# A change to a kernel

A Trainium2 kernel in Tile. Each change is traced through the code before it is run; then its result is given, and at the end why.

## The inputs

From the reference program:

~~~python
D_MODEL = 1024
BATCH = 1
SEQ = 256
DEPTH = 2
CHUNK = 64
Q_BLOCK = 128
P_DIM = 256
MLA_HEADS = 8
MLA_NOPE = 64
MLA_ROPE = 32
MLA_V = 64
Q_LORA = 256
KV_LORA = 256
ROPE_BASE = 10000.0
SB_HEADS = 8
SB_DIM = 64
FOX_HEADS = 16
FOX_DIM = 64
D_FF = ((-(-8 * D_MODEL // 3)) + 255) // 256 * 256
DEEPNORM_ALPHA = (2.0 * DEPTH) ** 0.25
DEEPNORM_BETA = (8.0 * DEPTH) ** -0.25
N_EVEN = (DEPTH + 1) // 2
N_ODD = DEPTH // 2
IN_A = Q_LORA + KV_LORA + MLA_ROPE
IN_B = 3 * SB_HEADS * SB_DIM
IN_C = 3 * FOX_HEADS * FOX_DIM + FOX_HEADS
MIX_A = MLA_HEADS * MLA_V + SB_HEADS * SB_DIM
MIX_C = FOX_HEADS * FOX_DIM
DEPTH_2 = 1
D_MIX = D_MODEL
RET_HEADS = 4
RET_DK = 128
RET_DV = 128
RET_CHUNK = 128
NSA_HEADS = 8
NSA_KV_GROUPS = 2
NSA_HPG = NSA_HEADS // NSA_KV_GROUPS
NSA_DH = 64
CMP_LEN = 32
CMP_STRIDE = 16
CMP_HID = 256
SEL_BLOCK = 64
SEL_TOPN = 16
WINDOW = 512
FORCED_SCORE = 1e9
ROPE_THETA = 10000.0
PEER_HEADS = 8
PEER_NKEYS = 128
PEER_TOPK = 16
PEER_DQ = 256
def setup_inputs(seed=0):
    out = dict(first_inputs(seed))
    for name, value in second_inputs(seed + 1).items():
        if name != "x":
            out[name + "_2"] = value
    return out
def setup_inputs(seed=0):
    import zlib
    import numpy as np
    out = dict(_drawn_inputs(seed))
    spreads = {}
    factors = {'a_q_norm': 8.0,
     'a_kv_norm': 8.0,
     'ple_b_gate': 8.0,
     'b_ada_2': 3.448,
     'g_norm_mix_2': 8.0,
     'pe_cmp_k_2': 8.0,
     'pe_cmp_v_2': 8.0,
     'w_cmp_k1_2': 3.569,
     'b_cmp_k1_2': 8.0,
     'w_cmp_k2_2': 3.546,
     'b_cmp_v1_2': 40.966,
     'g_norm_ffn_2': 7.647,
     'g_norm_final_2': 7.789}
    for name, (base, spread) in spreads.items():
        noise = np.random.default_rng([zlib.crc32(name.encode()), seed]).standard_normal(out[name].shape)
        drawn = base * np.exp(spread * noise) if base else spread * noise
        out[name] = __import__('jax').numpy.asarray(drawn.astype(out[name].dtype))
    for name, factor in factors.items():
        out[name] = (out[name] * factor).astype(out[name].dtype)
    return out
~~~

## The kernel

This version passes the check below. Parts that the changes do not touch are left out, as marked.

~~~python
import math
from contextlib import ExitStack
import numpy as np
import concourse.bass as bass
import concourse.tile as tile
from concourse import mybir
from concourse.ap import dram_disjoint_views
F32 = mybir.dt.float32
F32R = mybir.dt.float32r
BF = mybir.dt.bfloat16
U32 = mybir.dt.uint32
I32 = mybir.dt.int32
AF = mybir.ActivationFunctionType
ALU = mybir.AluOpType
AX = mybir.AxisListType
PSUM = bass.MemoryType.PSUM
DRAM = bass.MemoryType.DRAM
NEG = -1e30
# ... lines 19 to 25 stand in the diff
DFF = 2816
NF = DFF // 128
W2C = [4, 4, 4, 4, 4, 2]
A_GROUPS = [352, 352, 352]
C_GROUPS = [400, 384, 256]
M_GROUPS = [384, 408, 512, 512, 512, 512, 512]
VEC = {}
_n = 0
for _k, _w in (("ln1g0", 8), ("ln1b0", 8), ("ln2g0", 8), ("ln2b0", 8), ("ln1g1", 8), ("ln1b1", 8),
               ("ln2g1", 8), ("ln2b1", 8), ("qn", 2), ("kvn", 2), ("gmix", 8), ("gffn", 8),
               ("bada", 48), ("c", 8), ("pek", 16), ("pev", 16)):
    VEC[_k] = (_n, _w)
    _n += _w
NVEC = _n
ROWS = ["ln1g0", "ln1b0", "ln2g0", "ln2b0", "pleb0", "ln1g1", "ln1b1", "ln2g1", "ln2b1", "pleb1",
        "bga1", "bga2", "gfin", "misc"]
CON = {}
CON_W = {}
for _c, _items in (("conP", (("ident", 128), ("ones", 128), ("iota", 128))),
                   ("con0", (("chunk", 128), ("pastT", 128), ("past01", 128), ("negtri", 128), ("mlatab", 256),
                             ("mlac", 64), ("mlas", 64))),
                   ("con1", (("causal", 128), ("cumu", 256), ("foxab", 4))),
                   ("conM", (("causal2", 128), ("retc", 256), ("rets", 256), ("nsac", 128), ("nsas", 128),
                             ("dmat", 1024), ("cmask", 32), ("csel", 8), ("cblk", 512), ("fold", 32)))):
    _n = 0
    for _k, _w in _items:
        CON[_k] = (_c, _n, _w)
        _n += _w
    CON_W[_c] = _n
def constants():
    f = np.float32
    out = {c: np.zeros((128, n), f) for c, n in CON_W.items()}
    def put(k, a):
        c, o, w = CON[k]
        a = np.asarray(a, f)
        out[c][:a.shape[0], o:o + w] = a.reshape(a.shape[0], w)
    i = np.arange(128)
    put("ident", np.eye(128))
    put("ones", np.ones((128, 128)))
    for k in ("causal", "causal2"):
        put(k, np.where(i[None, :] <= i[:, None], 0.0, NEG))
    put("chunk", np.where(i[None, :] // 64 <= i[:, None] // 64, 0.0, NEG))
    past = i[:, None] < i[None, :]
    put("pastT", np.where(past, 0.0, NEG))
    put("past01", past)
    put("negtri", -(i[:, None] >= i[None, :]).astype(f))
    put("cumu", np.arange(128)[:, None] <= np.arange(256)[None, :])
    def rope(dim):
        inv = (1.0 / (f(10000.0) ** (np.arange(0, dim, 2, dtype=f) / f(dim)))).astype(f)
        ang = (np.arange(256, dtype=f)[:, None] * inv[None, :]).astype(f)
        return np.cos(ang), np.sin(ang)
    def tok(a):
        return a.reshape(2, 128, -1).transpose(1, 0, 2)
    c, s = rope(32)
    put("mlac", tok(np.concatenate([c, c], 1)))
    put("mlas", tok(np.concatenate([-s, s], 1)))
    put("mlatab", np.concatenate([np.ones((64, 256)), c.T, c.T, -s.T, s.T], 0))
    c, s = rope(128)
    put("retc", tok(np.concatenate([c, c], 1)))
    put("rets", tok(np.concatenate([-s, s], 1)))
    c, s = rope(64)
    put("nsac", tok(np.concatenate([c, c], 1)))
    put("nsas", tok(np.concatenate([-s, s], 1)))
    dm = np.zeros((128, 4, 256))
    d = np.arange(256)[None, :] - np.arange(128)[:, None]
    for h in range(4):
        lg = np.log1p(-(2.0 ** (-5.0 - h)))
        dm[:, h] = np.where(d >= 0, np.exp(np.where(d >= 0, d, 0) * lg), 0.0) * 128.0 ** -0.5
    put("dmat", dm)
    put("iota", np.broadcast_to(i, (128, 128)))
    ab = np.zeros((32, 4))
    ab[0::2] = [0.0, 1.0, -8.0, 0.0]
    ab[1::2] = [8.0, 0.0, 0.0, 1.0]
    put("foxab", ab)
    t = np.arange(256).reshape(2, 128).T
    n = np.arange(16)
    cm = np.where((16 * n + 31 <= t[:, :, None]) & (n < 15), 0.0, NEG)
    put("cmask", cm)
    put("fold", i[:, None] % 32 == np.arange(32)[None, :])
    put("csel", i[:, None] // 16 == np.arange(8)[None, :])
# ... lines 106 to 124 left out
def prep(z):
# ... lines 126 to 157 left out
    for l in range(2):
# ... lines 159 to 162 left out
        for h in range(2):
            k = 0
            for i, n in enumerate(W2C):
# ... lines 166 to 178 left out
    for i, a in enumerate([np.concatenate([kc, ks, kw], 1), np.concatenate([vc, vs, vw, gt.reshape(D, 24)], 1), nq, rq, rk, rv, rg]):
# ... lines 180 to 191 left out
    o["up"] = np.ascontiguousarray(z["peer_up_2"][0])
# ... lines 193 to 199 left out
        for nm in ("ln1", "ln2"):
# ... lines 201 to 213 left out
        for nm in ("ln1", "ln2"):
# ... lines 215 to 227 left out
def build(tc, nc, I, out, dbg=None):
    P = 128
    es = ExitStack()
    cp = es.enter_context(tc.tile_pool(name="cp", bufs=1))
    wp = es.enter_context(tc.tile_pool(name="wp", bufs=1))
    xp = es.enter_context(tc.tile_pool(name="xp", bufs=2))
# ... lines 234 to 237 left out
    def nm(s):
        cnt[0] += 1
        return f"{s}_{cnt[0]}"
    def acc():
        return ps.tile([P, 512], F32, tag="acc", name=nm("acc"))
    def mt():
        return ps.tile([P, 512], F32, tag="mt", name=nm("mt"))
# ... lines 245 to 259 left out
    ga = cp.tile([P, 2, D], F32, name="ga")
# ... lines 261 to 265 left out
    def load(src, n, part, lo_eng=None, before=None, behind=None):
# ... lines 267 to 274 left out
        for o in range(0, n, part):
            hi = wp.tile([P, 1024], F32R, tag="wh", name=nm("wh"), bufs=4)
            lo = wp.tile([P, 1024], F32R, tag="wl", name=nm("wl"), bufs=4)
            eng = dve if lo_eng is None else lo_eng[(o // part) % len(lo_eng)]
            i = act.copy(hi[:, :part], r[:, o:o + part])
            j = eng.tensor_sub(lo[:, :part], r[:, o:o + part], hi[:, :part].bitcast(F32))
# ... lines 281 to 290 left out
    class Ordered:
        def __init__(self, eng, on):
            self.eng, self.on, self.last = eng, on, None
        def __getattr__(self, name):
            f = getattr(self.eng, name)
            def issue(*args, **kw):
                inst = f(*args, **kw)
                if self.on:
                    after(inst, self.last)
                self.last = inst
# ... lines 301 to 312 left out
    def mm3(o, lh, ll, rh, rl, first, last):
        mm(o, lh, rh, start=first, stop=False)
        mm(o, lh, rl, start=False, stop=False)
        mm(o, ll, rh, start=False, stop=last)
# ... lines 317 to 320 left out
        if dbg is not None and key in dbg:
# ... lines 322 to 330 left out
    def csl(half):
        return slice(half * 512, (half + 1) * 512)
# ... lines 333 to 337 left out
    def token_major(T, srcs, widths_kc, n, cb, K=8, hook=None, tail=0, before=None, lo_eng=None, behind=None,
                    between=None):
        banks = [acc(), acc()]
        last = []
        k = 0
        for src, kc in zip(srcs, widths_kc):
            for h, l in load(src, kc * n, 2 * n, lo_eng, None if k else before, behind):
                for kk in range(2):
# ... lines 346 to 348 left out
                    if k >= K - tail:
                        last.append((k, h[:, s], l[:, s]))
# ... lines 351 to 354 left out
        for tt in range(2):
            if tt and between:
                between()
            for k, h, l in last:
# ... lines 359 to 375 left out
        after(act.activation(r, var, AF.Sqrt, bias=eps, scale=scale), prev)
        dve.reciprocal(r, r)
        return r
    def transposed(src, g=None, b=None, between=None):
        T = T_tiles(range(4))
        ms = [mt().rearrange("p (k t) -> p k t", k=2) for _ in range(4)]
        for tt in range(2):
# ... lines 383 to 387 left out
        if g is None:
            for j in range(4):
                T["last"] = put_hl(*T[j], ms[j])
            return T
        for j0 in (0, 2):
# ... lines 393 to 404 left out
            for j, t in zip((j0, j0 + 1), ts):
                if j:
                    T["last"] = put_hl(*T[j], t)
        return T
    def halves_T(src, g=None, b=None):
        T = T_tiles(range(4))
        ms = []
        def half(tt):
            if not ms:
                ms.extend(mt().rearrange("p (k t) -> p k t", k=2) for _ in range(4))
# ... lines 415 to 417 left out
            for j in range(4):
# ... lines 419 to 430 left out
                T["last", tt] = T["last"] = put_hl(h, l, t)
# ... lines 432 to 435 left out
    def layer_norm(r, grow, brow, between=None):
        parts = (slice(0, 384), slice(384, 768))
        rest = slice(768, D)
        for tt in range(2):
            st = sp.tile([P, 2, 6], F32, tag="st", name=nm("st"), bufs=2)
            mv = sp.tile([P, 3], F32, tag="mv", name=nm("mv"))
            for hh in range(2):
                dve.bn_stats(st[:, hh], r[:, tt, csl(hh)])
# ... lines 444 to 458 left out
        for half in range(2):
# ... lines 460 to 463 left out
    def new_x():
        return xp.tile([P, 2, D], F32, tag="x", name=nm("x"))
    def residual(x, r):
        def cb(tt, half, b):
            dve.scalar_tensor_tensor(r[:, tt, csl(half)], x[:, tt, csl(half)], ROOT2, b, op0=ALU.mult, op1=ALU.add)
        return cb
    def logits(q, k, mask, rows=128):
        banks = [mt(), mt()]
# ... lines 472 to 487 left out
    def transposeP(pt):
        outs = []
        for j in range(2):
            m = mt()
# ... lines 492 to 527 left out
    def act_set(i, prev=None):
        prev = prev or act.last
# ... lines 530 to 559 left out
    def ada_sum(g, a):
        br = row("bga1" if g == 2 else "bga2") if g in (2, 5) else None
        for hh in range(2):
            m = acc()
            if br is not None:
                mm(m, C("ones"), a[:, csl(hh)], start=True, stop=True)
                ada["adds"].append((ga[:, g // 3, csl(hh)], m, br[:, csl(hh)]))
# ... lines 567 to 573 left out
    def square_sum(x, tt, half):
        sq = sp.tile([P, 512], BF, tag="sqd", name=nm("sqd"), bufs=1)
        act.activation(sq, x[:, tt, csl(half)], AF.Square, accum_out=sqs[:, tt, half:half + 1])
    def rms_rows(x, xn, tt):
# ... lines 578 to 580 left out
        rooted = act.last
        i = dve.tensor_scalar(xn[:, tt, csl(0)], x[:, tt, csl(0)], rs, None, op0=ALU.mult)
        act.activation(xn[:, tt, csl(1)], x[:, tt, csl(1)], AF.Copy, scale=rs)
# ... lines 584 to 592 left out
    def ple_proj(half):
        (h, lo), (wh, wl) = ple["x"], ple["w"]
        for tt in range(2):
            b = acc()
            for k in range(2):
                mm3(b, h[:, k, tsl(tt)], lo[:, k, tsl(tt)], wh[:, csl(k)], wl[:, csl(k)], k == 0, k == 1)
            after(act.copy(ple["out"][:, tt, csl(half)], b), normed[0])
    def ffn_ple(x, l, ada_ids, gb):
        with tc.tile_pool(name=f"ff{l}", bufs=1) as fp:
# ... lines 602 to 605 left out
            ada["gate"] = T["last"]
# ... lines 607 to 619 left out
            r = new_x()
# ... lines 621 to 636 left out
            r2 = new_x()
            mark = ple["mark"] = {}
            def cbp(tt, half, b):
                t = fp.tile([P, 512], F32, tag="plet", name=nm("plet"), bufs=2)
                mark["b", tt] = dve.tensor_add(t, b, br[:, csl(half)])
# ... lines 642 to 644 left out
                dve.tensor_mul(t, t, pr[:, tt, csl(half)])
                mark["x", tt] = dve.tensor_add(r2[:, tt, csl(half)], t, r[:, tt, csl(half)])
# ... lines 647 to 652 left out
            halves(T, f"pg_{l}", cbp, between=lambda: half_T(1),
                   behind=[(None, normed[2])] * 2 + [(None, T["last", 0])] * 2)
# ... lines 655 to 662 left out
    x = new_x()
    identb = cp.tile([P, P], BF, name="identb")
    sc = cp.tile([P, 8], F32, name="sc")
    def load_x_T(j):
        s = csl(j)
# ... lines 668 to 676 left out
    with tc.tile_pool(name="a0", bufs=1) as hp:
# ... lines 678 to 689 left out
        with tc.tile_pool(name="a0p", bufs=1) as pp0:
# ... lines 691 to 717 left out
            def small_T(xn, g, tag):
                m = mt().rearrange("p (k t) -> p k t", k=2)
# ... lines 720 to 742 left out
            mkr = mt()
# ... lines 744 to 767 left out
        with tc.tile_pool(name="a0a", bufs=2) as ap:
# ... lines 769 to 783 left out
            def sb_z(m, j, a, last):
                q, k = QK[j][a * 64:(a + 1) * 64, 0], QK[j][a * 64:(a + 1) * 64, 1]
                mm(m[:, 0:256], k[:, 0:128], q, start=True, stop=last)
                mm(m[:, 256:384], k[:, 128:256], q[:, 128:256], start=last, stop=last)
            def sb_soft(j):
                SBS[j] = []
                ms = [mt(), mt()]
# ... lines 791 to 803 left out
            def sb_att(j):
                ATT[j] = []
                for a in range(2):
                    s = SBS[j][a]
                    m2 = mt()
# ... lines 809 to 835 left out
            r = new_x()
# ... lines 837 to 844 left out
    with tc.tile_pool(name="a1", bufs=1) as hp:
# ... lines 846 to 868 left out
        def rest_T():
            ada_sum(*ada["late"].pop(0))
            half_T(1)
            ada_adds(T["last"])
# ... lines 873 to 875 left out
        m = mt()[:32]
# ... lines 877 to 913 left out
        r = new_x()
# ... lines 915 to 926 left out
    def make(eng, first=None):
# ... lines 928 to 935 left out
        after(eng.tensor_sub(lo, r, hi.bitcast(F32)), first)
# ... lines 937 to 940 left out
    with tc.tile_pool(name="a2", bufs=1) as hp:
# ... lines 942 to 949 left out
        def rope_tm(b, nh, d, cc, s_):
            A = hp.tile([P, 512], F32, tag="ropeA", name=nm("rA"), bufs=2)[:, :nh * d].rearrange("p (h d) -> p h d", h=nh)
# ... lines 952 to 954 left out
            dve.tensor_mul(A, bv, cc[:, None, :].to_broadcast([P, nh, d]))
            dve.tensor_mul(Bt[:, :, :hd], bv[:, :, hd:], s_[:, None, :hd].to_broadcast([P, nh, hd]))
            dve.tensor_mul(Bt[:, :, hd:], bv[:, :, :hd], s_[:, None, hd:].to_broadcast([P, nh, hd]))
            return A, Bt
# ... lines 959 to 966 left out
        def cbm0(tt, b):
            A, Bt = rope_tm(b, 6, 64, ctab("nsac", tt), ctab("nsas", tt))
            for d in range(2):
                pool_.tensor_add(kvc[:, 0, tt, :, d], A[:, 0:2], Bt[:, 0:2])
            pool_.tensor_add(ksw[:, tt].rearrange("p a (g d) -> p (a g) d", g=2), A[:, 2:6], Bt[:, 2:6])
# ... lines 972 to 976 left out
        def cbm2(tt, b):
            A, Bt = rope_tm(b, 8, 64, ctab("nsac", tt), ctab("nsas", tt))
            pool_.tensor_add(nqr[:, tt].rearrange("p (h d) -> p h d", h=8), A, Bt)
        def cbm3(tt, b):
            act.activation(sg[:, tt], b, AF.Silu)
        def cbrope(dst):
            def f(tt, b):
                A, Bt = rope_tm(b, 4, 128, ctab("retc", tt), ctab("rets", tt))
                pool_.tensor_add(dst[:, tt].rearrange("p (h d) -> p h d", h=4), A, Bt)
# ... lines 986 to 988 left out
        def tr4(dst, srcs):
            m = mt()
            for i, s in enumerate(srcs):
# ... lines 992 to 1000 left out
        def blocks(n):
            c2 = hp.tile([P, 2, 256], F32, tag="c2", name=nm("c2"))
            m = mt().rearrange("p (g t) -> p g t", g=2)
# ... lines 1004 to 1023 left out
        def hidden_sum(n):
            four = hp.tile([P, 256], F32, tag="hid4", name=nm("hid4"))
            act.copy(four, HID[n])
            b = mt()[:32, :256]
# ... lines 1028 to 1033 left out
        def compressed_T(n):
            hid = HID[n]
            hidT = hp.tile([P, 2, 128], F32, tag="hidT", name=nm("hidT"))
            m = mt()
# ... lines 1038 to 1043 left out
        def compressed(n):
# ... lines 1045 to 1047 left out
            m = mt()
# ... lines 1049 to 1063 left out
        def cmp_logits(tt):
            m = mt()[:, :128]
# ... lines 1066 to 1083 left out
        def cmp_T():
            m = mt()
# ... lines 1086 to 1104 left out
        py = []
# ... lines 1106 to 1111 left out
        def ret_scores(h_):
            m = mt()
# ... lines 1114 to 1141 left out
        def ret_out(y):
            oT.update(T_tiles((2, 3)))
            for j2 in range(2):
                m = mt()
# ... lines 1146 to 1173 left out
            return f
        def first():
            compressed(1)
            PT = transposeP(PS.pop(0))
            cmp_logits(0)
            cmp_logits(1)
            nsa_logits(1)
            nsa_pv(0, PT)
        group8(T, "m_g3", 512, cbrope(rqk[0]), hook={1: lambda: (compressed(0), compressed_T(1)), 2: first, 6: step(1, cmp_T)})
        group8(T, "m_g4", 512, cbrope(rqk[1]), hook={2: step(2), 4: lambda: ret_T(0), 6: step(3)})
        group8(T, "m_g5", 512, cbv, hook={2: step(4), 4: lambda: ret_T(1), 6: step(5)})
        def scores(*hs):
            return lambda: [ret_scores(h) for h in hs]
        group8(T, "m_g6", 512, cbm3, hook={2: scores(0, 1), 4: step(6), 6: scores(2, 3)})
        py += [acc(), acc()]
        for h_ in range(4):
            ret_pv(h_)
        y = ret_norm()
        step(7)()
        xm = new_x()
        act_set(3)
        def cbo(tt, half, b):
            t = hp.tile([P, 512], F32, tag="ropeA", name=nm("mo"), bufs=2)
            mark["b", tt] = dve.tensor_mul(t, b, ga[:, 0, csl(half)])
            mark["x", tt] = dve.tensor_add(xm[:, tt, csl(half)], t, x[:, tt, csl(half)])
            square_sum(xm, tt, half)
            if half:
                mark["n", tt], _ = rms_rows(xm, x, tt)
        halves(oT, "m_out", cbo, hook={4: lambda: ret_out(y)})
    dump("x4", xm)
    for first in (mark["x", 0], mark["n", 0]):
        make(dve, first)
    T = transposed(x, am[:, 1], modT[:, 2], between=lambda: ada_sum(5, last_ada[0]))
    ada_adds(T["last"])
    x = xm
    pp = es.enter_context(tc.tile_pool(name="pp", bufs=1))
    NE, NA = 64, 24
    cnt_b = []
    store = {}
    nxt = [0]
    spare = []
    def block(n=512):
        return pp.tile([P, 516], F32, tag="A", name=nm("A"), bufs=NA)[:, :n]
    def quarters(A):
        return A.rearrange("p (q w) -> p q w", q=4)[:, :, 0:128]
    def keep(e, home=None):
        if NA0 <= e < NB0:
            store[e] = home if home is not None else block(516)
            return quarters(store[e])
        store[e] = home[:, 0:512] if home is not None else spare.pop(0) if spare else block()
        return store[e].rearrange("p (q w) -> p q w", q=4)
    def feed(eng, lag):
        while order and freed and freed[0] <= now[0] - lag:
            freed.pop(0)
            make(eng)
    def down_steps():
        A, b = keep(TURN[nxt[0]]), acc()
        nxt[0] += 1
        for a in range(2):
            h, l = made.pop(0)
            for k in range(8):
                xh, xl = T[k // 2]
                mm3(b[:, a * 256:(a + 1) * 256], h[:, tsl(k)], l[:, tsl(k)], xh[:, k % 2], xl[:, k % 2], k == 0, k == 7)
                if k == 7:
                    freed.append(now[0])
                    if a:
                        act.activation(A, b.rearrange("p (q w) -> p q w", q=4), AF.Gelu_apprx_tanh)
                yield
    run = [None, 0]
    def fill(n, eng, lag):
        now[0] += 1
        feed(eng, lag)
        for _ in range(n):
            if run[1] == 0:
                if nxt[0] == NST:
                    return
                run[:] = [down_steps(), 16]
            next(run[0])
            run[1] -= 1
    def more_down(w=None):
# ... lines 1254 to 1260 stand in the diff
    with tc.tile_pool(name="rp", bufs=1) as rp:
        sk = [block() for _ in range(4)]
        for i, s in enumerate(sk):
            nc.sync.dma_start(s, I["sk"][:, csl(i)])
        idx = rp.tile([P, 2, 16, 8, 4], BF, name="idxf")
        vals = block().rearrange("p (a h s k) -> p a h s k", a=2, h=8, s=2)
        tv = rp.tile([P, 8, 16], F32, name="tv")
        tj = rp.tile([P, 8, 16], U32, name="tj")
        iu = block().bitcast(U32).rearrange("p (a h s k) -> p a h s k", a=2, h=8, s=2)
        slotw = rp.tile([P, P], F32, name="slotw")
        slotb = rp.tile([P, 2, P, 4], BF, name="slotb")
        slotp = rp.tile([P, P, 3, 4], BF, name="slotp")
        iota1 = rp.tile([P, P], BF, name="iota1")
        iota4 = rp.tile([P, 16, 4], BF, name="iota4")
        oh2 = xp.tile([P, 2, 16, 128], BF, tag="x", name="oh2")
        cand = xp.tile([P, 8, 112], F32, tag="row", name="cand", bufs=2)
        L2 = xp.tile([P, 2, 8, P], BF, tag="row", name="L2", bufs=2)
        def top16(rows):
            for v, vout, iout in rows:
                dve.max(vout[:, 0:8], v)
            for v, vout, iout in rows:
                dve.max_index(iout[:, 0:8], vout[:, 0:8], v)
            for v, vout, iout in rows:
                dve.match_replace(v, vout[:, 0:8], v, -3e38)
            for v, vout, iout in rows:
                dve.max(vout[:, 8:16], v)
            for v, vout, iout in rows:
                dve.max_index(iout[:, 8:16], vout[:, 8:16], v)
        def query(c, w):
            q = block()
            act.copy(q, feat_pair(T, w=w, by_k=c == 0))
            return q.rearrange("p (a t) -> p a t", a=2)
        def scores(c, q):
            m = mt()
            for tt in range(2):
                for p_ in range(2):
                    mm(m[:, tsl(tt * 2 + p_)], q[:, p_, tsl(tt)], sk[c // 2][:, tsl(2 * (c % 2) + p_)], start=True, stop=True)
            S = block()
            act.copy(S, m)
            return S.rearrange("p (a b n) -> p a b n", a=2, b=2)
        def key_rows(c, S):
            return [(S[:, tt, p_], vals[:, tt, c, p_], iu[:, tt, c, p_]) for tt in range(2) for p_ in range(2)]
        def pair_rows(tt, c, n=1):
            v, o = vals[:, tt, c:c + n], cand[:, c:c + n]
            dve.tensor_add(o[:, :, 0:64].rearrange("p h (a b) -> p h a b", a=4),
                           v[:, :, 0, 0:4, None].to_broadcast([P, n, 4, 16]),
                           v[:, :, 1, None, :].to_broadcast([P, n, 4, 16]))
            dve.tensor_add(o[:, :, 64:112].rearrange("p h (a b) -> p h a b", a=12),
                           v[:, :, 0, 4:16, None].to_broadcast([P, n, 12, 4]),
                           v[:, :, 1, None, 0:4].to_broadcast([P, n, 12, 4]))
            return [(cand[:, i], tv[:, i], tj[:, i]) for i in range(c, c + n)]
        def slots(tt):
            for p_ in range(2):
                act.copy(idx[:, p_], iu[:, tt, :, p_].rearrange("p h r -> p r h")[:, :, :, None].to_broadcast([P, 16, 8, 4]))
            ev = block()[:, 0:384].rearrange("p (a h k) -> p a h k", a=3, h=8)
            w = ev[:, 2]
            fill(8, dve, 1)
            dve.tensor_sub(w, tv, tv[:, :, 0:1].to_broadcast([P, 8, 16]))
            act.activation(w, w, AF.Exp)
            ab_ = block().bitcast(U32).rearrange("p (a n) -> p a n", a=4)
            abf = rp.tile([P, 5, 128], BF, tag="abf", name=nm("abf"))
            j = tj.rearrange("p h k -> p (h k)")
            for i, (n, op) in enumerate(((4, ALU.logical_shift_right), (2, ALU.logical_shift_right),
                                         (15, ALU.bitwise_and), (3, ALU.bitwise_and))):
                dve.tensor_scalar(ab_[:, i], j, n, None, op0=op)
            dve.tensor_copy(abf[:, 0:4], ab_)
            far = abf[:, 4]
            dve.tensor_scalar(far, abf[:, 0], 4.0, None, op0=ALU.is_ge)
            dve.tensor_scalar(abf[:, 1], abf[:, 1], -12.0, None, op0=ALU.add)
            dve.tensor_sub(abf[:, 1::2], abf[:, 1::2], abf[:, 0:4:2])
            dve.tensor_mul(abf[:, 1::2], abf[:, 1::2], far[:, None, :].to_broadcast([P, 2, 128]))
            dve.tensor_add(abf[:, 0:4:2], abf[:, 0:4:2], abf[:, 1::2])
            fill(6, dve, 1)
            ohs = []
            for p_ in range(2):
                oh = oh2[:, p_]
                dve.tensor_tensor(oh.rearrange("p r (a b) -> p r a b", b=4),
                                  abf[:, 2 * p_].rearrange("p (a b) -> p a b", b=4)[:, None].to_broadcast([P, 16, 32, 4]),
                                  iota4[:, :, None, :].to_broadcast([P, 16, 32, 4]), op=ALU.is_equal)
                oh4 = oh.rearrange("p r (h k d) -> p (r h) k d", h=8, d=4)
# ... lines 1341 to 1351 left out
            for p_, oh in enumerate(ohs):
                dve.tensor_add(ev[:, p_].rearrange("p h k -> p (h k)"), oh[:, 0], oh[:, 1])
            return ev
        def slots_T(tt, ev):
            m = mt()
# ... lines 1357 to 1366 left out
        def gen_chunk(ch):
            stg = rp.tile([P, P, 16], F32, tag="stg", name=nm("stg"), bufs=2)
            for q8 in range(2):
# ... lines 1370 to 1376 left out
                for q4 in range(2):
# ... lines 1378 to 1382 left out
                    m = mt()
                    for i in range(4):
# ... lines 1385 to 1387 left out
                        mm(cnt_b[0][:, ch // 8 * NJ:(ch // 8 + 1) * NJ], R[:, 4 * q4 + i], L[:, 4 * q4 + i, 2 * NA0:2 * NB0],
# ... lines 1389 to 1393 left out
        for _ in range(2):
            make(dve, T["last"])
# ... lines 1396 to 1412 left out
        for tt in range(2):
# ... lines 1414 to 1434 left out
    dve.on = False
    mp_ = es.enter_context(tc.tile_pool(name="mp", bufs=2))
    W = 257
    Pd = nc.dram_tensor("Pd", (NJ * P, W), F32, kind="Internal").ap()
    Pv = dram_disjoint_views(Pd, NJ)
    wk = xp.tile([P, 1024], F32, tag="row", name="wk", bufs=2)
    Mf, uf = wk[:, 0:2 * NJ].bitcast(BF), wk[:, 784:784 + NJ].bitcast(BF)
    M = Mf.rearrange("p (c j) -> p c j", c=4)
    totf = wk[:NJ, 224:480].bitcast(BF)
    totb = totf.rearrange("p (c t) -> p c t", c=4)
    pr = wk[:, 224:224 + 4 * NJ]
    posi = wk[:, 672:672 + NJ].bitcast(U32)
    u2 = uf.rearrange("p (b j) -> p b j", b=2)
    few = wk[:, 784:792]
# ... lines 1449 to 1451 left out
    pool_.iota(pid[:, 0:1].bitcast(I32), pattern=[[0, 1]], base=0, channel_multiplier=1)
    act.copy(oneb, C("ones"))
    dve.tensor_copy(pid[:, 1:2], pid[:, 0:1].bitcast(I32))
    dve.tensor_scalar(tri, C("iota"), pid[:, 1:2], None, op0=ALU.is_gt)
    dve.tensor_scalar(uf, cnt_b[0][:, 0:2 * NJ], 0.5, None, op0=ALU.is_gt)
    dve.tensor_mul(M[:, 1], u2[:, 0], u2[:, 1])
    dve.tensor_sub(M[:, 0:3:2], u2, M[:, 1, None, :].to_broadcast([P, 2, NJ]))
    dve.tensor_sub(M[:, 3], oneb[:, :NJ], u2[:, 0])
    dve.tensor_sub(M[:, 3], M[:, 3], M[:, 2])
    b = mt()
    for c in range(4):
        mm(b[:NJ, tsl(c)], M[:, c], oneb, start=c == 0, stop=c == 3)
    act.copy(totf, b[:NJ])
# ... lines 1465 to 1468 left out
    def load_gates():
        if groups:
            g = groups.pop(0)
            gates[g] = mp_.tile([P, 2048], F32, tag="sg", name=nm("G"), bufs=3).rearrange("p (c e t) -> p c e t", c=16, e=8)
            nc.sync.dma_start(gates[g], Gd[:, :, 8 * g:8 * g + 8, :].rearrange("c p e t -> p c e t"))
    def weigh(e):
        G, A = gates[e // 4], store[e]
        free = not NA0 <= e < NB0
        for a in range(2):
            i = 2 * e + a
            g = G[:, :, i % 8].rearrange("p (b c) t -> p b c t", b=2)
            o = A.rearrange("p (q w) -> p q w", q=4)[:, 2 * a:2 * a + 2, 0:128].rearrange("p b (c t) -> p b c t", c=8)
            dve.tensor_mul(o, o, g)
            if not free:
                pool_.iota(A[:, 258 * a + 128:258 * a + 129].bitcast(I32), pattern=[[0, 1]], base=i * P,
                           channel_multiplier=1)
        if free:
            return
        for a in range(2):
            j = 2 * (e - NA0) + a
            nc.gpsimd.indirect_dma_start(Pv[j], bass.IndirectOffsetOnAxis(ap=posi[:, j:j + 1], axis=0),
                                         A[:, 258 * a:258 * a + W], None)
        store.pop(e)
    def hl_pair():
        return (mp_.tile([P, 2, 256], F32R, tag="ph", name=nm("ph")),
                mp_.tile([P, 2, 256], F32R, tag="pl", name=nm("pl")))
    def parts(r, used=(0, 1)):
        ws = {}
        for a in used:
            h = wp.tile([P, 1024], F32R, tag="wh", name=nm("wh"), bufs=4)
            l = wp.tile([P, 1024], F32R, tag="wl", name=nm("wl"), bufs=4)
            put_hl(h, l, r[:, a * 1024:(a + 1) * 1024])
            ws[a] = (h, l)
        return ws
    def up(banks, ph, pl, u, a, tt, half, first, last):
        mm3(banks[tt][half], ph[:, a, tsl(tt)], pl[:, a, tsl(tt)], u[a][0][:, csl(half)], u[a][1][:, csl(half)],
            first, last)
    def static_parts(e):
        ph, pl = hl_pair()
        put_hl(ph, pl, store.pop(e).rearrange("p (a t) -> p a t", a=2))
        r = wp.tile([P, 2048], F32, tag="wr", name=nm("wr"), bufs=4)
        nc.sync.dma_start(r.rearrange("p (a d) -> p a d", a=2),
                          I["up"][2 * e * P:(2 * e + 2) * P].rearrange("(a p) d -> p a d", a=2))
        return ph, pl, parts(r)
    def static_up(e, ph, pl, u, first=False):
        for a in range(2):
            for tt in range(2):
                for half in range(2):
                    up(upb, ph, pl, u, a, tt, half, first and a == 0, False)
    def row_parts(i, used):
        tts = set(used[0]) | set(used[1])
        tiles = [a for a in range(2) if used[a]]
        o, n = (0, W) if len(tts) == 2 else (128 * min(tts), 129)
        Pc = block(516).rearrange("p (a w) -> p a w", a=2)
        a0, a1 = tiles[0], tiles[-1] + 1
        nc.sync.dma_start(Pc[:, a0:a1, o:o + n],
                          Pd[(2 * i + a0) * P:(2 * i + a1) * P, o:o + n].rearrange("(a p) w -> p a w", p=P))
        if i % 7 < 3:
            r = mp_.tile([P, 2048], F32, tag="sg", name=nm("wr"), bufs=3)
        else:
            r = wp.tile([P, 2048], F32, tag="wr", name=nm("wr"), bufs=4)
        for a in tiles:
            nc.gpsimd.indirect_dma_start(r[:, a * 1024:(a + 1) * 1024], None, I["up"],
                                         bass.IndirectOffsetOnAxis(ap=Pc[:, a, 128:129].bitcast(U32), axis=0))
        ph, pl = hl_pair()
        b0, b1 = min(tts), max(tts) + 1
        v = Pc.rearrange("p a (b w) -> p a b w", b=2)[:, a0:a1, b0:b1, 0:128]
        put_hl(*(x.rearrange("p a (b t) -> p a b t", b=2)[:, a0:a1, b0:b1] for x in (ph, pl)), v)
        return ph, pl, parts(r, tiles)
    def row_up(i, used):
        ph, pl, u = row_parts(i, used)
        for a in range(2):
            for tt in used[a]:
                for half in range(2):
                    up(upb, ph, pl, u, a, tt, half, False, False)
    w29 = load(I["dn"][TURN[nxt[0]]], 2048, 1024)
    b = mt()
    mm(b[:, :4 * NJ], tri, Mf, start=True, stop=False)
    for c in range(4):
        o = b[:, c * NJ:(c + 1) * NJ]
        mm(o, totb[:, c], tri[:NJ, :NJ], start=False, stop=False)
        for c_ in range(c):
            mm(o, totb[:, c_], oneb[:NJ, :NJ], start=False, stop=False)
        mm(b[:, 4 * NJ + c:4 * NJ + c + 1], totb[:, c], oneb[:NJ, 0:1], start=False, stop=c == 3)
    dve.tensor_mul(pr, Mf, b[:, :4 * NJ])
    dve.tensor_add(pr[:, 0:2 * NJ], pr[:, 0:2 * NJ], pr[:, 2 * NJ:4 * NJ])
    dve.tensor_add(posi, pr[:, 0:NJ], pr[:, NJ:2 * NJ])
# ... lines 1556 to 1566 stand in the diff
    def blocks_of(j):
        return [tt for tt, t in ((0, j < T0), (1, T1 <= j < T2)) if t]
    early = {6: 4, 12: 5, 19: 0}
    dve.on = True
    last, total, steps = 0, len(work), NB0 - nxt[0] + 1
    for k in range(NE - nxt[0]):
        more_down(None if k else w29)
        while work and work[0] < max(nxt[0] - 1, NST) and total - len(work) < (k + 1) * total // steps:
            weigh(work.pop(0))
            if len(work) % 4 == 2:
                load_gates()
        if k in early:
            e = early[k]
            static_up(e, *static_parts(e), first=k == min(early))
    while work:
        weigh(work.pop(0))
    dve.on = False
    for e in (1, 2, 3):
        static_up(e, *static_parts(e))
    order_ = [(i, (blocks_of(2 * i), blocks_of(2 * i + 1))) for i in range(NJ // 2)]
    two = [x for x in order_ if len(x[1][0]) + len(x[1][1]) == 4]
    one = [x for x in order_ if 0 < len(x[1][0]) + len(x[1][1]) < 4]
    one = [x for xs in zip(one[:len(one) // 2], one[len(one) // 2:]) for x in xs] + one[2 * (len(one) // 2):]
    seq = []
    while two or one:
        if two:
            seq.append(two.pop(0))
        if one:
            seq.append(one.pop(0))
    rest = list(range(NB0, NE - 1))
    gap = len(seq) // (len(rest) + 1)
    for n, q in enumerate(seq):
        row_up(*q)
        if rest and n % gap == gap - 1:
# ... lines 1601 to 1629 stand in the diff
        for half in range(2):
            for a in range(2):
                up(upb, ph, pl, u, a, tt, half, False, a == 1)
            s = csl(half)
            dve.tensor_mul(xf[:, tt, s], upb[tt][half], ga[:, 1, s])
            dve.tensor_add(xf[:, tt, s], xf[:, tt, s], x[:, tt, s])
            square_sum(xf, tt, half)
        ss = sp.tile([P, 1], F32, tag="ss", name=nm("ss"))
        dve.tensor_add(ss, sqs[:, tt, 0:1], sqs[:, tt, 1:2])
        rs = rstd_of(ss, eps6, 1.0 / D, [P, 1])
        for half in range(2):
            s = csl(half)
            dve.tensor_mul(xg[:, tt, s], xf[:, tt, s], gfin[:, s])
            if half:
                act.activation(xg[:, tt, s], xg[:, tt, s], AF.Copy, scale=rs)
            else:
                dve.tensor_scalar(xg[:, tt, s], xg[:, tt, s], rs, None, op0=ALU.mult)
            (nc.scalar if half else nc.sync).dma_start(out[tt, :, s], xg[:, tt, s])
    es.close()
def kernel(**inputs):
    import concourse.bacc as _bacc
    from concourse.bass_utils import run_bass_kernel_spmd as _run
    arrays = prep(inputs)
    nc = _bacc.Bacc("TRN2", target_bir_lowering=False, num_devices=1)
    ins = {k: nc.dram_tensor(k, v.shape, mybir.dt.from_np(v.dtype), kind="ExternalInput").ap() for k, v in arrays.items()}
    out = nc.dram_tensor("out_dram", (2, 128, D), F32, kind="ExternalOutput").ap()
    with tile.TileContext(nc) as tc:
        build(tc, nc, ins, out)
    r = _run(nc, [arrays], core_ids=[0])
    return r.results[0]["out_dram"].reshape(1, 256, D)
~~~

## The check

Each version is built for the chip and then run in the instruction-level simulator with its race detector on. The run must end, and the outputs must be finite and agree with the reference within bounds. A version can fail by a data race, a semaphore race, a deadlock, NaN or inf, wrong values, a read of memory that it has not written, or a refusal by the build. The simulator fills memory that was never written with NaN and refuses most reads of bytes that still belong to an earlier tile. Tile gives a tile its slot at its first write; tiles of one tag take their slots in the order in which the code first writes them, while other ready work may be reordered; a deadlock over slots is found when the kernel is built. The race detector takes semaphore waits and drains, with what follows from them, as order. Queue order serves between TensorE's matmuls and transposes, except in the row-tile case below; on another engine it does not order a compute instruction's write after an earlier compute instruction's read, whatever the distance. It also counts as data races, when nothing orders them, two engines on one PSUM bank and 32-partition quadrant, reads included; two matmuls from different row tiles of one tiling mode into one bank and quadrant; and two Pool instructions in which different Q7 cores both read or both write the same 16 partitions, the cores being counted from each operand's start partition. A wait on an engine's compute instruction covers its earlier compute instructions. Most reads of SBUF or PSUM bytes last written under another tensor's name are refused, padding included.

## Change 1, to the kernel above

~~~diff
--- before.py
+++ after.py
@@ -19,7 +19,8 @@
 TAIL = 8
 NST, NA0, NB0 = 28, 6, 62
 NJ = 2 * (NB0 - NA0)
-T0, T1, T2 = 71, 24, 96
+T0, T1, T2 = 62, 24, 90
+T0M, T2M = 72, 97
 TURN = list(range(NA0, NST)) + list(range(NA0)) + list(range(NST, 64))
 ROOT2 = 4.0 ** 0.25
 D = 1024
@@ -1254,7 +1255,7 @@
         e = TURN[nxt[0]]
         nxt[0] += 1
         w = w or load(I["dn"][e], 2048, 1024)
-        A = keep(e, mp_.tile([P, 516], F32, tag="B", name=nm("B"), bufs=2) if e >= 30 and e % 8 >= 6 else None)
+        A = keep(e, mp_.tile([P, 516], F32, tag="B", name=nm("B"), bufs=2) if e in (30, 31, 62, 63) else None)
         act.activation(A, feat_pair(T, bank=mt, w=w).rearrange("p (q w) -> p q w", q=4), AF.Gelu_apprx_tanh)
     Gd = dr.tile([16, P, P, 16], F32, name="Gd")
     dve.on = True
@@ -1556,11 +1557,13 @@
     dve.tensor_copy(few[:, 0:4], b[:, 4 * NJ:4 * NJ + 4])
     dve.tensor_add(few[:, 1:2], few[:, 1:2], few[:, 0:1])
     dve.tensor_add(few[:, 2:3], few[:, 2:3], few[:, 1:2])
-    for i, (n, op) in enumerate(((T1, ALU.is_lt), (T0, ALU.is_gt), (T2, ALU.is_gt))):
-        dve.tensor_scalar(few[:, i:i + 1], few[:, i:i + 1], 128.0 * n, None, op0=op)
+    for o, i, n, op in ((3, 1, T0, ALU.is_gt), (4, 2, T2, ALU.is_gt), (0, 0, T1, ALU.is_lt), (1, 1, T0M, ALU.is_gt),
+                        (2, 2, T2M, ALU.is_gt)):
+        dve.tensor_scalar(few[:, o:o + 1], few[:, i:i + 1], 128.0 * n, None, op0=op)
+    flags = few[:, 5:7].bitcast(I32)
+    dve.tensor_add(flags[:, 0:1], few[:, 3:4], few[:, 4:5])
     dve.tensor_add(few[:, 0:1], few[:, 0:1], few[:, 1:2])
-    flag = few[:, 4:5].bitcast(I32)
-    dve.tensor_add(flag, few[:, 0:1], few[:, 2:3])
+    dve.tensor_add(flags[:, 1:2], few[:, 0:1], few[:, 2:3])
     for _ in range(2):
         load_gates()
     upb = [[acc(), acc()], [acc(), acc()]]
@@ -1601,29 +1604,36 @@
             static_up(rest[0], *static_parts(rest.pop(0)))
     e = NE - 1
     ph, pl, u = static_parts(e)
-    v = nc.values_load(flag[0:1, 0:1])
     engines = (pe, dve, act, pool_)
-    for eng in engines:
-        eng.last = None
-    with tc.If(v > 0, preferred_fallthrough_block=False):
-        more = [[mt(), mt()], [mt(), mt()]]
-        out_of = [(i, [[tt for tt in range(2) if tt not in blocks_of(2 * i + a)] for a in range(2)]) for i in range(NJ // 2)]
+    def left_out(flag, covered, asked):
+        need = lambda j: [tt for tt in asked(j) if tt not in covered(j)]
+        out_of = [(i, [need(2 * i), need(2 * i + 1)]) for i in range(NJ // 2)]
         out_of = [(i, used) for i, used in out_of if used[0] or used[1]]
         todo = [[(i, a) for i, used in out_of for a in range(2) if tt in used[a]] for tt in range(2)]
-        for i, used in out_of:
-            ph_, pl_, u_ = row_parts(i, used)
-            for a in range(2):
-                for tt in used[a]:
-                    for half in range(2):
-                        up(more, ph_, pl_, u_, a, tt, half, (i, a) == todo[tt][0], (i, a) == todo[tt][-1])
-        for tt in range(2):
-            for half in range(2):
-                t = block()
-                dve.tensor_mul(t, more[tt][half], ga[:, 1, csl(half)])
-                dve.tensor_add(x[:, tt, csl(half)], x[:, tt, csl(half)], t)
-    for eng in engines:
-        eng.last = None
+        v = nc.values_load(flag)
+        for eng in engines:
+            eng.last = None
+        with tc.If(v > 0, preferred_fallthrough_block=False):
+            more = [[mt(), mt()], [mt(), mt()]]
+            for i, used in out_of:
+                ph_, pl_, u_ = row_parts(i, used)
+                for a in range(2):
+                    for tt in used[a]:
+                        for half in range(2):
+                            up(more, ph_, pl_, u_, a, tt, half, (i, a) == todo[tt][0], (i, a) == todo[tt][-1])
+            for tt in range(2):
+                for half in range(2):
+                    t = block()
+                    dve.tensor_mul(t, more[tt][half], ga[:, 1, csl(half)])
+                    dve.tensor_add(x[:, tt, csl(half)], x[:, tt, csl(half)], t)
+        for eng in engines:
+            eng.last = None
+    def wider(j):
+        return [tt for tt, t in ((0, j < T0M), (1, T1 <= j < T2M)) if t]
+    left_out(flags[0:1, 0:1], blocks_of, wider)
+    left_out(flags[0:1, 1:2], wider, lambda j: [0, 1])
     gfin = row("gfin")
+    dve.on = True
     act_set(3)
     xf, xg = new_x(), new_x()
     for tt in range(2):
~~~

### Trace

1. The diff, in order.
 - Constants: T0 71→62, T2 96→90, new T0M=72, T2M=97; T1 stays 24.
 - `more_down`: tag "B" (bufs=2) is now used by e in (30,31,62,63); 38, 39, 46, 47, 54 and 55 move to tag "A" (24 slots).
 - Flags: `few` columns 0 to 4 take comparisons, and columns 5 and 6 become two int32 flags.
 - Tail: the one `tc.If` becomes `left_out`, called twice, each call with four `mt()` banks, row loads and adds into `x`.
 - After `gfin`: `dve.on = True` is added ahead of the final normalisation, which uses tag "x" (bufs=2).

2. Flag arithmetic. `few = wk[:, 784:792]` has 8 columns, so `few[:, 5:7]` fits. Columns 0 to 3 come from `b`, and then the sums give few1=c0+c1 and few2=c0+c1+c2. The loop runs (3←1), (4←2), (0←0), (1←1), (2←2). Is a count overwritten before it is read? few1 and few2 are read into columns 3 and 4 before columns 1 and 2 are overwritten, and the old column 3 is not read again. `flags[:, 0:1]` then adds columns 3 and 4, both just written. `flags[:, 1:2]` adds few0 (already summed with few1) and few2. All names lie in `wk`, and a VectorE add with fp32 inputs and an int32 output is what the old flag used. The suspicion closes on the tuple order.

3. Does the coverage hold? Rows are sorted tt0-only, both, tt1-only, none.
 - `blocks_of` gives tt0 for j<62 and tt1 for 24≤j<90.
 - `wider` gives j<72 and 24≤j<97.
 - Call 1 handles tt0 on 62..71 and tt1 on 90..96, guarded by few1>7936 or few2>11520.
 - Call 2 handles tt0 on 72..111 and tt1 on 0..23 and 97..111, guarded by few0<3072, few1>9216 or few2>12416.
 Any row beyond the first bound but within the wider one raises flag 0, and any beyond the wider bound raises both. Nothing is added twice, because the two sets are disjoint. The values are complete.

4. Loops of `left_out`, by hand.
 - Call 1: i=31..35 have used ([0],[0]), i=45..47 have ([1],[1]), and i=48 has ([1],[]). `todo[0]` runs from (31,0) to (35,1), and `todo[1]` from (45,0) to (48,0).
 - For i=48, tiles=[0], a0=0, a1=1, o=128, n=129. Pc columns 128..256 are loaded: the index in 128 and the values in 129..256. `v` takes b=1, which is columns 129..256, and `up` reads `ph[:, 0, tsl(1)]`. Every byte read was written.
 - Call 2: `todo[0]` runs from (36,0) to (55,1), and `todo[1]` from (0,0) to (55,1). i=48 has ([0],[0,1]), so it loads all W columns.
 Each `more[tt][half]` is its own PSUM tile, started by its first matmul and stopped by its last. The Trainium skill says that `first_mm` clears the whole bank on the quadrants written, and here no second group shares the bank. This closes.

5. The main row pass. Pairs: i=0..11 tt0 only, 12..30 both, 31..44 tt1 only. So `two` has 19 entries, `one` has 26, `seq` has 45, `rest=[62]` and gap=22. The static block 62 goes in at n=21, and 63 stays for the end. The start flag belongs to the early static block and the stop to the last one, neither of which moves.

6. Tag "B". Does 62 wait for ever on 30 or 31? The last use of these is the scatter in `weigh`, and 62 is produced at the end of the down loop, so the slots can be free by then. For tag "A", six more residents share 24 slots, while `work` is built in lines that are left out; the peak cannot be formed from the printed lines. The place stays open and carries little weight.

7. Now `dve.on = True`. In `Ordered`, `if self.on: after(inst, self.last)` chains each VectorE instruction behind the previous one in code order. `left_out` ends with `eng.last = None`, so the chain starts at the first VectorE instruction after it, and from there every VectorE instruction in the tail is linked. Before the change `dve.on = False`, set after the `while work` loop, still stood here, so these instructions could be reordered.

8. Which tiles hold tag "x" here? The pool is `xp` with bufs=2, and `new_x` uses tag "x".
 - `xm = new_x()` and then `x = xm`: it is live and read in the tail.
 - The older `x` is last read by `transposed(x, ...)`; `oh2` (tag "x") is the next tile of that tag and is dead after the `slots` work.
 - `xf, xg = new_x(), new_x()` come later.
 At its first write `xf` takes the slot that `xm` does not hold. `xg` can only get the slot of `xm`, since `xf` is live until the end.

9. When is the slot of `xm` free? The release waits for all its accessors. The last are `dve.tensor_add(xf[:, tt, s], xf[:, tt, s], x[:, tt, s])` for tt=1, half 0 and half 1. The tail in code order on VectorE is:
 - tt=0: mul xf, add x, twice; add ss; reciprocal in `rstd_of`; `dve.tensor_mul(xg[:, 0, s], xf[:, 0, s], gfin[:, s])`, the first write of `xg`;
 - tt=1: mul xf, add x, twice; and so on.
 With the chain off, the tt=1 adds may go ahead of the first write of `xg`: they need only `upb[1]`, `ga`, `xf` and `x`. With the chain on, the tt=1 mul of xf follows the tt=0 writes of xg.

10. Does another path break the cycle? The first write of `xg` needs a slot; the slot needs both tt=1 reads of `x`; those reads are chained behind the first write of `xg`. A ScalarE write of `xg` cannot come first to help: `act.activation(xg...)` reads what the VectorE mul of half 1 produced. Could a third slot exist? `xp` is made with `bufs=2`, and `new_x` passes no bufs of its own. Could `xm` be released early? `x` is also read by `left_out` in code before the tail, but the tt=1 reads remain. The cycle stands, and it depends on neither data nor flags.

11. Weighing. The flags, coverage and PSUM groups of the two conditional blocks hold. The slots of "A" cannot be totalled. The added `dve.on = True` is expected to leave three live tiles on two slots, with the release ordered behind the write that waits for it. This is certain on every schedule and would be met when the kernel is built, before any value is computed. The forecast is a deadlock over the slots of tag "x".

Verdict before the run: it deadlocks (chance of passing: 7 in 100).

### Result

The version deadlocked.

~~~text
DeadlockException: Deadlock detected!
Tile x_2986_19211 (needed by I-19237, InstTensorTensor from kernel.py::298) is waiting for a slot of tag 'x' of pool 'xp' (bufs=2); all of that tag's slots are held by x_1435_8588, x_2985_19210.
If the tiles on a line above must be live at the same time, raise bufs= for their tag or give some of them another tag.
  line 1666, in kernel: with tile.TileContext(nc) as tc:
~~~

## Trying a fix

Steps 8 to 10 hold the fault. `x_2986_19211` is `xg`, and I-19237 is its first write; `x_1435_8588` is `xm` and `x_2985_19210` is `xf`, on the two slots of `xp`. `dve.on = True` closes the cycle; dropping `xg` as a separate tile removes it and keeps that line.

~~~diff
--- before.py
+++ after.py
@@ -1636,5 +1636,6 @@
     dve.on = True
     act_set(3)
-    xf, xg = new_x(), new_x()
+    xf = new_x()
+    xg = xf
     for tt in range(2):
         for half in range(2):
~~~

Only `xm` and `xf` now need tag "x", so two slots suffice with the chain on. The product with `gfin` overwrites a half of `xf` whose Square is finished, since `rs` needs both sums, and nothing reads the old values afterwards. The other token block is untouched. The risk is a second fault behind the deadlock, in the conditional blocks or in the slots of "A", which the build had not finished proving. A pass is likely. Chance of passing: 88 in 100.

The patched version passed the check.

The run confirms that the patched version passes, its `dve.on = True` included; it was not run on a chip. The patch cures the fault for the check and undoes no part of the change. It gives up a separate output tile: each product with `gfin` must follow its Square, an order the chain already gave. The forecast's "since `rs` needs both sums" leaves a link out: the product does not read `rs`, but is chained behind its reciprocal.

## Why change 1 failed

The rule comes from the message and the stated Tile behaviour: a tile gets its slot at its first write, so a write for which no slot is free must not be ordered ahead of the last use that frees one.

In the kernel before the change `dve.on = False` was still in force in the tail, so the tt=1 additions could be scheduled before `xg` took its slot.

On a chip. The build stops while the instructions are being ordered, so no program exists and nothing reaches a chip.

On a chip. The build stops while the instructions are being ordered, so no program exists and nothing reaches a chip.

The trace in hindsight. The forecast was right, and steps 8 to 10 decided it.

Step 3 has one false clause, "any beyond the wider bound raises both". A count few0<3072 enters only `flags[:, 1:2]`. This does no harm, because tt1 on rows 0..23 is handled only in call 2. Its other bounds (7936, 11520, 9216, 12416) recount correctly, as do the pairs of steps 4 and 5.

Step 6 rested on left-out lines for the tag "A" total. The patched version keeps those tags, so its pass settles that doubt. The body of `after` is also left out; step 7 inferred its effect from its use.

To carry over. When a change turns on in-order issue for an engine, list the tiles of each tag live in that region, and check that no tile's first write is chained ahead of the last read that must free its slot.
